# A change to a kernel

A Trainium2 kernel in raw Bass. Each change is traced through the code before it is run; then its result is given, and at the end why.

## The inputs

From the reference program:

~~~python
D_MODEL = 1024
BATCH = 1
SEQ = 512
DEPTH = 1
MIX_WIDTH = D_MODEL
RET_HEADS = 4
RET_DK = MIX_WIDTH // (2 * RET_HEADS)
RET_DV = MIX_WIDTH // (2 * RET_HEADS)
RET_WIDTH = RET_HEADS * RET_DV
RET_CHUNK = 128
DIFF_HEADS = 4
DIFF_DQK = MIX_WIDTH // (4 * DIFF_HEADS)
DIFF_DV = 2 * DIFF_DQK
DIFF_WIDTH = DIFF_HEADS * DIFF_DV
Q_BLOCK = 128
IN_SPLITS = [RET_HEADS * RET_DK, RET_HEADS * RET_DK, RET_WIDTH, RET_WIDTH,
             DIFF_HEADS * 2 * DIFF_DQK, DIFF_HEADS * 2 * DIFF_DQK, DIFF_WIDTH]
IN_COLS = sum(IN_SPLITS)
IN_OFFSETS = [int(o) for o in np.cumsum(IN_SPLITS)[:-1]]
PEER_HEADS = 8
PEER_TOPK = 16
N_KEYS = 128
N_EXPERTS = N_KEYS * N_KEYS
PEER_DQ = 256
PEER_TOKEN_BLOCK = 128
RMS_EPS = 1e-6
NEG_INF = -1e30
CHUNK = 64
EPS = 1e-6
N_HEADS_A = 8
N_KV_A = 2
HEAD_DIM = 64
ROT_DIM = HEAD_DIM // 4
ROPE_THETA = 500000.0
N_IDX_HEADS = 8
IDX_DIM = 32
IDX_ROT_DIM = IDX_DIM // 4
TOPK_MAX = 256
WIDTH_A = N_HEADS_A * HEAD_DIM
N_POOL_GROUPS = 4
def setup_inputs(seed=0):
    out = dict(first_inputs(seed))
    for name, value in second_inputs(seed + 1).items():
        if name != "x":
            out[name + "_2"] = value
    return out
def setup_inputs(seed=0):
    import zlib
    import numpy as np
    out = dict(_drawn_inputs(seed))
    spreads = {}
    factors = {'diff_lambda': 6.481,
     'diff_subln_g': 3.642,
     'norm_ffn_g': 3.312,
     'norm_g_2': 5.734,
     'merge_bias_2': 8.0,
     'q_norm_g_2': 8.0,
     'k_norm_g_2': 8.0}
    for name, (base, spread) in spreads.items():
        noise = np.random.default_rng([zlib.crc32(name.encode()), seed]).standard_normal(out[name].shape)
        drawn = base * np.exp(spread * noise) if base else spread * noise
        out[name] = __import__('jax').numpy.asarray(drawn.astype(out[name].dtype))
    for name, factor in factors.items():
        out[name] = (out[name] * factor).astype(out[name].dtype)
    return out
~~~

## The kernel

This version passes the check below. Parts that the changes do not touch are left out, as marked.

~~~python
from concourse import mybir
import concourse.bass as bass
import numpy as np
F32 = mybir.dt.float32
F32R = mybir.dt.float32r
F16 = mybir.dt.float16
I32 = mybir.dt.int32
U32 = mybir.dt.uint32
ALU = mybir.AluOpType
ACT = mybir.ActivationFunctionType
AX_X = mybir.AxisListType.X
P = 128
T = 512
D = 1024
TT = T // P
# ... lines 16 to 18 left out
NEG = -1e30
# ... lines 20 to 26 left out
IDX_HEADS, IDX_DIM = 8, 32
# ... lines 28 to 32 left out
        self.engine = engine
# ... lines 34 to 37 left out
    def wait_ge(self, semaphore, value):
        if self.passed.get(semaphore.num, 0) < value:
            self.engine.wait_ge(semaphore, value)
            self.passed[semaphore.num] = value
    def step(self, instruction):
        instruction.then_inc(self.own, 1)
        self.steps += 1
        return self.steps
    def settle(self, n=None):
        self.wait_ge(self.own, self.steps if n is None else n)
# ... lines 48 to 50 left out
    def tensor(self, name, shape, dtype):
        size = int(np.prod(shape[1:])) * mybir.dt.size(dtype)
        made = self.nc.alloc_sbuf_tensor_at(name, list(shape), dtype, offset=self.at)
        self.at += (size + 63) // 64 * 64
        return made
def semaphores(nc, names):
    return [nc.alloc_semaphore(name) for name in names.split()]
class Signals:
    def __init__(self, nc):
        self.tensor_step, self.scalar_step, self.vector_step, self.pool_step = semaphores(
            nc, "tensor_step scalar_step vector_step pool_step")
        self.tables_arrived, self.lambda_arrived, self.subln_arrived, self.alibi_arrived, self.decay_arrived = semaphores(
            nc, "tables_arrived lambda_arrived subln_arrived alibi_arrived decay_arrived")
        self.x_arrived = semaphores(nc, "x_arrived0 x_arrived1 x_arrived2 x_arrived3")
        self.weights_arrived = semaphores(nc, "weights_arrived0 weights_arrived1 weights_arrived2")
        self.weights_high, self.weights_low, self.multiplied = semaphores(nc, "weights_high weights_low multiplied")
        (self.norm_squared_act, self.norm_squared_dve, self.norm_mean, self.norm_root, self.norm_scale,
         self.scales_spread, self.turned, self.turned_high, self.turned_low) = semaphores(
            nc, "norm_squared_act norm_squared_dve norm_mean norm_root norm_scale scales_spread turned turned_high turned_low")
        self.evicted_act, self.evicted_dve = semaphores(nc, "evicted_act evicted_dve")
        (self.lambda_summed, self.lambda_powered, self.diff_scored, self.diff_biased, self.diff_negated,
         self.diff_powered, self.diff_softmaxed, self.diff_turned, self.diff_copied, self.diff_multiplied,
         self.diff_head_out) = semaphores(
            nc, "lambda_summed lambda_powered diff_scored diff_biased diff_negated diff_powered diff_softmaxed "
                "diff_turned diff_copied diff_multiplied diff_head_out")
        (self.ret_scored, self.ret_weighted, self.ret_multiplied, self.ret_head_out, self.diff_squared,
         self.ret_squared, self.head_scaled, self.x_added) = semaphores(
            nc, "ret_scored ret_weighted ret_multiplied ret_head_out diff_squared ret_squared head_scaled x_added")
        (self.subkeys_arrived, self.query_act, self.query_dve, self.keys_scored, self.scores_act, self.scores_dve,
         self.gate_shifted, self.gate_powered, self.picked) = semaphores(
            nc, "subkeys_arrived query_act query_dve keys_scored scores_act scores_dve gate_shifted gate_powered picked")
        self.gates_cleared, self.gates_placed = semaphores(nc, "gates_cleared gates_placed")
        self.gates_added = semaphores(nc, " ".join(f"gates_added{i}" for i in range(ADDED)))
        self.picked_turned, self.picked_moved, self.hot_parts, self.gates_built, self.gates_moved, self.gates_stored = semaphores(
            nc, "picked_turned picked_moved hot_parts gates_built gates_moved gates_stored")
        self.u_arrived = semaphores(nc, "u_arrived0 u_arrived1 u_arrived2 u_arrived3")
        self.u_high, self.u_low, self.hidden_summed, self.hidden_out = semaphores(
            nc, "u_high u_low hidden_summed hidden_out")
        self.hidden_stored = semaphores(nc, "hidden_stored0 hidden_stored1 hidden_stored2")
        self.gate_arrived = semaphores(nc, "gate_arrived0 gate_arrived1")
        self.hidden_arrived = semaphores(nc, "hidden_arrived0 hidden_arrived1")
        self.v_arrived = semaphores(nc, "v_arrived0 v_arrived1")
        self.v_high, self.v_low, self.gated, self.gated_high, self.gated_low, self.v_multiplied, self.v_added = semaphores(
            nc, "v_high v_low gated gated_high gated_low v_multiplied v_added")
        self.places_ready, self.row_weighed, self.rows_added = semaphores(nc, "places_ready row_weighed rows_added")
        self.units_arrived = semaphores(nc, "units_arrived0 units_arrived1")
        self.rows_arrived = semaphores(nc, " ".join(f"rows_arrived{i}" for i in range(ROWS)))
        (self.tables_two_arrived, self.rotary_arrived, self.rotary_reduced, self.rotary_ready, self.gains_ready,
         self.last_squared, self.gained_squared) = semaphores(
            nc, "tables_two_arrived rotary_arrived rotary_reduced rotary_ready gains_ready last_squared gained_squared")
# ... lines 101 to 111 stand in the diff
            nc, "b_high b_low a_high_turned a_high a_low gate_moved gate_opened branch_b branch_a combined y_high y_low "
                "out_added out_stored")
class Group:
# ... lines 115 to 119 left out
class WeightStream:
# ... lines 121 to 130 left out
    def add(self, name, weights, columns, token_major, n_banks=4, first_row=0):
        view = weights.rearrange("(k p) c -> p k c", p=P)[:, :, columns[0]:columns[1]]
# ... lines 133 to 135 left out
        for k in range(0, tiles, rows):
            k = (k + first_row) % tiles
            before = self.multiplied_after[-1] if self.chunks else 0
            self.chunks.append((view[:, k:k + rows, :], rows, width))
            self.multiplied_after.append(before + n_banks)
# ... lines 141 to 155 left out
        self.bank = [nc.alloc_psum_tensor(f"bank{i}", [P, BANK], F32) for i in range(8)]
# ... lines 157 to 166 left out
def constants():
# ... lines 168 to 176 left out
    allowed = np.where(key < chunk_end, 0.0, NEG)
# ... lines 178 to 191 left out
        region = Region(nc, (nc.sbuf_base + 63) // 64 * 64)
        self.x = region.tensor("x", [P, TT, D], F32)
        self.ident = region.tensor("ident", [P, P], F32)
# ... lines 195 to 228 left out
    engine.matmul(out, lh, rh, start=first, stop=False)
    engine.matmul(out, lh, rl, start=False, stop=False)
    return engine.matmul(out, ll, rh, start=False, stop=last)
# ... lines 232 to 287 left out
def spread_scales(m, keep, spread, scale, tiles):
    for t in tiles:
        m.dve.engine.tensor_scalar(spread[:, t, :], keep.ident[:, :], scale[:, t:t + 1], None, ALU.mult).then_inc(m.s.scales_spread, 1)
# ... lines 291 to 305 left out
class Mixing:
    def __init__(self, m, keep):
        nc = m.nc
        region = Region(nc, keep.end)
# ... lines 310 to 317 left out
        self.feature, self.token = feature, token
        self.mix = region.tensor("mix", [P, TT, D], F32)
        ret_weights_at = region.at
# ... lines 321 to 326 stand in the diff
        self.lambda_sums = region.tensor("lambda_sums", [P, 4], F32)
        self.lam = self.lambda_sums[:, 0:1]
        self.subln = region.tensor("subln", [P, DIFF_DV], F32)
        self.small = region.tensor("mix_small", [P, 64], F32)
        self.nothing = region.tensor("nothing", [P, CLEARED], F32)
# ... lines 332 to 335 left out
        assert early.at <= early_end
        late = Region(nc, keep.end)
# ... lines 338 to 344 stand in the diff
EVICTED_DVE = {"diff_k": 0, "diff_v": 4, "ret_q": 6, "ret_k": 8, "ret_v": 10}
def evicted(m, name, i):
# ... lines 347 to 369 left out
def mixing_tensor(m, keep, b):
    pe, s = m.pe, m.s
    ident = keep.ident[:, :]
# ... lines 373 to 381 left out
    def score(i):
        h, t = DIFF_ITEMS[i]
# ... lines 384 to 391 left out
    def weigh(i):
        h, t = DIFF_ITEMS[i]
# ... lines 394 to 400 stand in the diff
        h, t = DIFF_ITEMS[i]
        pe.wait_ge(s.diff_copied, i + 1)
        pe.wait_ge(*evicted(m, "diff_v", 2))
        pe.wait_ge(*evicted(m, "diff_v", 3))
        if t == 0:
            m.await_bank(7)
        for j in range(t + 1):
            step = pe.engine.matmul(m.bank[7][:, t * P:t * P + P], b.turned_weights[i % 2][:, j * P:j * P + P],
                                    b.token["diff_v"][:, j, h * P:h * P + P], start=(j == 0), stop=(j == t))
        step.then_inc(s.diff_multiplied, 1)
        if t == TT - 1:
# ... lines 412 to 425 stand in the diff
        for _ in range(DIFF_HEADS + TT):
            yield
# ... lines 428 to 477 left out
def mixing_scalar(m, keep, b):
# ... lines 479 to 483 left out
    act.engine.dma_start(keep.ident[:, :], dram["identity"]).then_inc(s.tables_arrived, 16)
# ... lines 485 to 492 left out
    halves, total, scratch, scale = small_columns(b.small)
    for pair in (0, 2):
        for t in (pair, pair + 1):
            act.wait_ge(s.x_arrived[t], 16)
            act.wait_ge(s.norm_squared_act, t)
            act.engine.activation(b.junks[0][:, :], x[:, t, half_of(0)], ACT.Square,
                                  accum_out=halves[:, 2 * t:2 * t + 1]).then_inc(s.norm_squared_act, 1)
# ... lines 500 to 502 left out
    for k in range(KT):
        act.wait_ge(s.turned, k + 1)
        act.engine.activation(b.h_high[:, k, :], m.bank[k][:, :], ACT.Copy, scale=keep.gains[0][:, k:k + 1]).then_inc(s.turned_high, 1)
    act.engine.dma_start(keep.alibi[:, :], dram["alibi"]).then_inc(s.alibi_arrived, 16)
    act.engine.dma_start(keep.decay[:, :], dram["decay"]).then_inc(s.decay_arrived, 16)
    def evict(name, i, out, source, func=ACT.Copy, scale=1.0):
        act.wait_ge(s.multiplied, m.stream.summed(name, i))
        act.engine.activation(out, source, func, scale=scale).then_inc(s.evicted_act, 1)
    act.wait_ge(s.turned_low, KT)
    project_scalar(m, "diff_q")
    for i in range(4):
        evict("diff_q", i, b.feature["diff_q"][:, i, :], m.bank[i][:, :], scale=DIFF_DQK ** -0.5)
# ... lines 515 to 522 left out
    act.engine.activation(b.lambda_sums[:, 2:4], b.lambda_sums[:, 0:2], ACT.Exp).then_inc(s.lambda_powered, 1)
    heads_out = []
    squared = {0: 0, 4: 0}
    def head_squares(first, h):
        sums = keep.head_scale[:, 4 * first:4 * first + 16]
        for t in range(TT):
            head = b.mix[:, t, (first + h) * P:(first + h) * P + P]
            act.wait_ge(s.diff_squared, squared[0])
            act.wait_ge(s.ret_squared, squared[4])
            act.engine.activation(b.junk[:, :], head, ACT.Square, accum_out=sums[:, 4 * t + h:4 * t + h + 1]).then_inc(
# ... lines 533 to 556 stand in the diff
                    act.wait_ge(s.diff_multiplied, w - 1)
                act.engine.activation(b.turned_weights[w % 2][:, 0:n], m.bank[6][:, 0:n], ACT.Copy).then_inc(s.diff_copied, 1)
                yield
            if 0 <= i - 1 < len(DIFF_ITEMS):
# ... lines 561 to 575 left out
    def retention():
        for h in range(RET_HEADS):
# ... lines 578 to 581 left out
            act.engine.activation(b.mix[:, :, BANK + h * P:BANK + h * P + P], m.bank[out][:, :].rearrange("p (t v) -> p t v", t=TT),
                                  ACT.Copy).then_inc(s.ret_head_out, 1)
# ... lines 584 to 591 left out
    def split_mix(k, bank):
        act.wait_ge(s.turned, KT + k + 1)
        act.engine.activation(b.mix_high[:, k, :], m.bank[bank][:, :], ACT.Copy).then_inc(s.turned_high, 1)
    act.wait_ge(s.multiplied, m.stream.summed("ret_gate", 3))
# ... lines 596 to 605 left out
    halves, total, scratch, scale = small_columns(keep.norm_small)
    for g in range(2):
        project_scalar(m, f"w_out{g}", lambda: next(background, None))
        for t in range(TT):
            act.wait_ge(s.x_added, 4 * g + t + 1)
            act.wait_ge(s.norm_squared_act, 4 + 4 * g + t)
            act.engine.activation(b.ret_weights[:, 0, :], keep.x[:, t, half_of(g)], ACT.Square,
                                  accum_out=halves[:, 2 * t + g:2 * t + g + 1]).then_inc(s.norm_squared_act, 1)
            if g and t % 2:
                rms_scalar(m, NORM_FFN[t // 2], scratch[:, t - 1:t + 1])
def mixing_vector(m, keep, b):
# ... lines 617 to 620 left out
    halves, total, scratch, scale = small_columns(b.small)
    for pair in (0, 2):
        two = slice(pair, pair + 2)
        for t in (pair, pair + 1):
            dve.wait_ge(s.x_arrived[t], 16)
            dve.wait_ge(s.norm_squared_dve, t)
            v.tensor_tensor_reduce(out=b.junks[1][:, :], in0=x[:, t, half_of(1)], in1=x[:, t, half_of(1)], scale=1.0, scalar=0.0,
                                   op0=ALU.mult, op1=ALU.add, accum_out=halves[:, 2 * t + 1:2 * t + 2]).then_inc(s.norm_squared_dve, 1)
# ... lines 629 to 631 left out
        dve.step(v.tensor_tensor(total[:, two], sums[:, :, 0], sums[:, :, 1], ALU.add))
        dve.settle()
        rms_vector(m, NORM_X[pair // 2], total[:, two], scratch[:, two], scale[:, two], D).then_inc(s.norm_scale, 1)
        dve.wait_ge(s.norm_scale, pair // 2 + 1)
        dve.wait_ge(s.tables_arrived, 80)
        spread_scales(m, keep, b.spread, scale, (pair, pair + 1))
    split_weights_vector(m, 0)
    for k in range(KT):
        dve.wait_ge(s.turned_high, k + 1)
        v.scalar_tensor_tensor(out=b.h_low[:, k, :], in0=m.bank[k][:, :], scalar=keep.gains[0][:, k:k + 1],
                               in1=b.h_high[:, k, :].bitcast(F32), op0=ALU.mult, op1=ALU.subtract).then_inc(s.turned_low, 1)
    def evict(name, i, out, source):
        dve.wait_ge(s.multiplied, m.stream.summed(name, i))
# ... lines 645 to 656 left out
    for n in range(2):
        v.tensor_tensor_reduce(out=b.lambda_rows[:, 2 * n, :], in0=b.lambda_rows[:, 2 * n, :], in1=b.lambda_rows[:, 2 * n + 1, :],
                               scale=1.0, scalar=0.0, op0=ALU.mult, op1=ALU.add,
                               accum_out=b.lambda_sums[:, n:n + 1]).then_inc(s.lambda_summed, 1)
    dve.wait_ge(s.lambda_powered, 1)
    dve.step(v.tensor_tensor(b.lam, b.lambda_sums[:, 2:3], b.lambda_sums[:, 3:4], ALU.subtract))
    dve.settle()
    dve.step(v.tensor_scalar(b.lam, b.lam, LAMBDA_INIT, None, ALU.add))
    dve.wait_ge(s.subln_arrived, 16)
    lam_ready = dve.step(v.tensor_scalar(b.subln[:, :], b.subln[:, :], 1.0 - LAMBDA_INIT, None, ALU.mult))
    heads_out = []
# ... lines 668 to 678 stand in the diff
                                   op0=ALU.mult, op1=ALU.add).then_inc(s.diff_biased, 1)
        dve.wait_ge(s.diff_biased, 2 * i + 2)
        dve.step(v.tensor_reduce(top, scores[:, :, 0:n], AX_X, ALU.max))
        dve.settle()
        v.tensor_scalar(top, top, -1.0, None, ALU.mult).then_inc(s.diff_negated, 1)
# ... lines 684 to 690 stand in the diff
        dve.step(v.tensor_scalar(share[:, 1:2], share[:, 1:2], b.lam, None, ALU.mult))
        dve.settle()
        dve.step(v.tensor_scalar(scores[:, 1, 0:n], scores[:, 1, 0:n], share[:, 1:2], None, ALU.mult))
        dve.settle()
        v.scalar_tensor_tensor(out=scores[:, 0, 0:n], in0=scores[:, 0, 0:n], scalar=share[:, 0:1], in1=scores[:, 1, 0:n],
                               op0=ALU.mult, op1=ALU.subtract).then_inc(s.diff_softmaxed, 1)
    def scale_heads(first, nth, factor):
        sums, scratch, scale = (keep.head_scale[:, 32 * n + 4 * first:32 * n + 4 * first + 16] for n in range(3))
        dve.wait_ge(s.ret_squared if first else s.diff_squared, 16)
        dve.step(rms_vector(m, nth, sums, scratch, scale, P))
        dve.settle()
        for t in range(TT):
            for h in range(4):
                head = b.mix[:, t, (first + h) * P:(first + h) * P + P]
                v.scalar_tensor_tensor(out=head, in0=head, scalar=scale[:, 4 * t + h:4 * t + h + 1], in1=factor(h, t),
# ... lines 706 to 718 stand in the diff
                yield
        for _ in range(DIFF_HEADS):
            yield
# ... lines 722 to 730 left out
    def retention():
        dve.wait_ge(s.diff_turned, len(DIFF_ITEMS))
# ... lines 733 to 747 left out
    def split_mix(k, bank):
        dve.wait_ge(s.turned_high, KT + k + 1)
        v.tensor_tensor(b.mix_low[:, k, :], m.bank[bank][:, :], b.mix_high[:, k, :].bitcast(F32), ALU.subtract).then_inc(s.turned_low, 1)
# ... lines 751 to 758 left out
    halves, total, scratch, scale = small_columns(keep.norm_small)
    def next_scales(pair):
# ... lines 761 to 763 left out
        dve.step(v.tensor_tensor(total[:, two], sums[:, :, 0], sums[:, :, 1], ALU.add))
        dve.settle()
        rms_vector(m, NORM_FFN[pair // 2], total[:, two], scratch[:, two], scale[:, two], D).then_inc(s.norm_scale, 1)
        dve.wait_ge(s.norm_scale, 2 + pair // 2 + 1)
        spread_scales(m, keep, b.spread, scale, (pair, pair + 1))
    background = retention_rows()
    for g in range(2):
        project_vector(m, f"w_out{g}", lambda: next(background, None))
        for t in range(TT):
            dve.wait_ge(s.multiplied, m.stream.summed(f"w_out{g}", t))
# ... lines 774 to 787 left out
HOT = 16
BLOCKS = P // HOT
BATCH = 4
# ... lines 791 to 797 stand in the diff
PAUSES = 7
GROUPS = N_KEYS // GROUP
STEPS = N_KEYS // PAIR
# ... lines 801 to 810 left out
class Peer:
    def __init__(self, m, keep):
        nc = m.nc
        region = Region(nc, keep.rows_at)
# ... lines 815 to 820 left out
        region.at = keep.rows_at + 36864
        self.scores_at = region.at
        self.scores = region.tensor("scores", [P, TT, HP, N_KEYS], F32)
# ... lines 824 to 828 left out
        region = Region(nc, after_scores)
        self.work = [region.tensor(f"top_work{i}", [P, 2 * N_KEYS], F32) for i in range(2)]
        self.cand = [region.tensor(f"candidates{i}", [P, PEER_TOPK, PEER_TOPK], F32) for i in range(2)]
        self.top = region.tensor("top", [P, HP, PEER_TOPK], F32)
# ... lines 833 to 841 left out
        self.total = region.tensor("gate_total", [P, 2, PEER_HEADS], F32)
        region = Region(nc, self.scores_at)
# ... lines 844 to 857 left out
        region = Region(nc, self.scores_at)
# ... lines 859 to 981 left out
    for n, (values, work, top, places) in enumerate(pairs):
# ... lines 983 to 985 left out
    for n, (values, work, top, places) in enumerate(pairs):
        dve.settle(rest[n])
        first[n] = dve.step(v.max(top[:, 8:16], work))
    for n, (values, work, top, places) in enumerate(pairs):
# ... lines 990 to 1057 left out
def place(m, keep, p, t):
# ... lines 1059 to 1063 left out
    if t == 0:
        dve.step(v.tensor_tensor(p.place_square[:, :], keep.ident[:, :], keep.counting[:, :], ALU.mult))
# ... lines 1066 to 1076 left out
    dve.step(v.scalar_tensor_tensor(out=both, in0=key2, scalar=float(of_key2), in1=first, op0=ALU.mult, op1=ALU.add))
# ... lines 1078 to 1080 left out
        dve.step(v.scalar_tensor_tensor(out=first, in0=key1, scalar=float(N_KEYS), in1=key2, op0=ALU.mult, op1=ALU.add))
# ... lines 1082 to 1087 left out
def clear_gates(m, b):
    pool, s = m.pool, m.s
    pool.step(pool.engine.memset(b.nothing[:, :], 0.0))
    pool.settle()
# ... lines 1092 to 1098 stand in the diff
    pool, s = m.pool, m.s
    gates = m.dram["gates"].rearrange("a j t -> (a j t)").rearrange("(n a) -> n a", a=1)
    pool.wait_ge(s.gates_cleared, 16 * CLEARINGS)
    def add(t, head):
        pool.wait_ge(s.gates_placed, t + 1)
        if head:
            pool.wait_ge(s.gates_added[t], 16 * PEER_TOPK * head)
        for i in range(head * PEER_TOPK, (head + 1) * PEER_TOPK):
# ... lines 1107 to 1109 left out
    for head in range(PEER_HEADS + ahead):
        if head < PEER_HEADS:
            add(0, head)
        if head >= ahead:
            add(1, head - ahead)
# ... lines 1115 to 1132 left out
def gates_scalar(m, keep, p):
# ... lines 1134 to 1138 left out
    for n in range(BLOCKS):
        for q in range(HOT // BATCH):
            at = n * HOT + q * BATCH
            act.wait_ge(s.gates_built, 4 * n + q + 1)
            act.engine.activation(p.stage[:, :, at:at + BATCH], m.bank[GATE_BANKS[q % 4]][:, :].rearrange("p (t k) -> p k t", t=BATCH),
                                  ACT.Copy, scale=1.0 / GATE_SCALE).then_inc(s.gates_moved, 1)
# ... lines 1145 to 1160 left out
    dve.step(v.scalar_tensor_tensor(out=p.parts[1][:, :], in0=gate[:, :], scalar=GATE_SCALE, in1=p.parts[0][:, :],
                                    op0=ALU.mult, op1=ALU.subtract))
# ... lines 1163 to 1485 left out
A_ITEMS = [(t, h) for t in range(TT) for h in range(A_HEADS)]
COLUMNS = IDX_DIM + IDX_HEADS
ROUNDS = K_SEL // 8
TABLES = 9
# ... lines 1490 to 1500 left out
        self.allowed = outs.tensor("allowed_sb", [P, T], F32)
# ... lines 1502 to 1504 left out
        self.relus = [outs.tensor(f"relu{i}", [P, T], F32) for i in range(2)]
# ... lines 1506 to 1513 left out
        self.top = outs.tensor("index_top", [P, 16], F32)
# ... lines 1515 to 1530 left out
        self.bias = rows.tensor("bias", [P, TT, T], F32)
# ... lines 1532 to 1541 left out
        self.weight = self.kiw[:, :, IDX_DIM:COLUMNS]
# ... lines 1543 to 1548 left out
        self.weights = [weights_region.tensor(f"weights{i}", [P, T], F32) for i in range(2)]
# ... lines 1550 to 1571 left out
        self.highest = self.small[:, 3, 0:32]
        self.total = keep.head_scale[:, 0:len(A_ITEMS)]
# ... lines 1574 to 1589 left out
def index_cost(t):
    return 0.2 + (t + 1) * P / 1000
# ... lines 1592 to 1602 left out
def attention_pieces(prepare, choosing, chosen, score, apply, multiply):
    yield from prepare
    n = len(A_ITEMS)
    for i in range(n + 2):
# ... lines 1607 to 1614 left out
        if 0 <= i - 2 < n:
            multiply(i - 2)
# ... lines 1617 to 1635 left out
            sp.wait_ge(s.out_added, 4 * half + t + 1)
            sp.engine.dma_start(out[t][:, half_of(half)], keep.x[:, t, half_of(half)]).then_inc(s.out_stored, 16)
    sp.wait_ge(s.out_stored, 16 * 2 * TT)
# ... lines 1639 to 1644 stand in the diff
    pool.wait_ge(s.tables_two_arrived, 16 * TABLES)
    for g, window in enumerate(POOL_WINDOWS):
        now, other = w.summing
        pool.settle()
        pool.step(pool.engine.tensor_copy(now[:, 16:16 + T], w.pooled[:, g, :]))
        pool.settle()
        step = 1
        while step < window:
            pool.step(pool.engine.tensor_tensor(other[:, 16:16 + T], now[:, 16:16 + T], now[:, 16 - step:16 + T - step], ALU.add))
            pool.settle()
            now, other = other, now
            step *= 2
        pool.step(pool.engine.tensor_tensor(now[:, 16:16 + 16], now[:, 16:16 + 16], w.pool_start[:, 16 * g:16 * g + 16], ALU.mult))
        pool.step(pool.engine.tensor_scalar(now[:, 32:16 + T], now[:, 32:16 + T], 1.0 / window, None, ALU.mult))
        pool.settle()
        pool.engine.tensor_tensor(w.pooled[:, g, :], now[:, 16:16 + T], w.pooled[:, g, :], ALU.subtract).then_inc(s.pooled, 1)
        pool.wait_ge(s.pooled, g + 1)
def two_tensor(m, keep, w, combining):
    pe, s = m.pe, m.s
    ident = keep.ident[:, :]
# ... lines 1665 to 1691 left out
        step = pe.engine.transpose(m.bank[4][:, t * COLUMNS:(t + 1) * COLUMNS], w.kiw_turned[:, t * P:t * P + P],
                                   ident[0:COLUMNS, 0:COLUMNS])
# ... lines 1694 to 1744 left out
    def score(i):
        t, head = A_ITEMS[i]
# ... lines 1747 to 1757 left out
    def apply(i):
        t, head = A_ITEMS[i]
# ... lines 1760 to 1765 left out
    def multiply(i):
        t, head = A_ITEMS[i]
        pe.wait_ge(s.a_copied, i + 1)
        if head == 0:
            m.await_bank(7)
        group = head // (A_HEADS // KV_HEADS)
        for j in range(t + 1):
            step = pe.engine.matmul(m.bank[7][:, head * HEAD_DIM:(head + 1) * HEAD_DIM], w.turned_weights[i % 2][:, j * P:j * P + P],
                                    w.kvi[:, j, P + group * HEAD_DIM:P + (group + 1) * HEAD_DIM], start=(j == 0), stop=(j == t))
        step.then_inc(s.a_multiplied, 1)
        if head == A_HEADS - 1:
            m.bank_freed[7] = (s.a_head_out, t + 1)
# ... lines 1778 to 1821 left out
def two_scalar(m, keep, w, combining):
# ... lines 1823 to 1842 left out
    def square(t, half):
# ... lines 1844 to 1848 left out
        act.engine.activation(w.squares[n % len(w.squares)][:, :], keep.x[:, t, half_of(half)], ACT.Square,
                              accum_out=w.last[0][:, n:n + 1]).then_inc(s.last_squared, 1)
# ... lines 1851 to 1866 left out
    for k in range(KT):
        act.wait_ge(s.turned, 3 * KT + k + 1)
        act.engine.activation(w.h_high[:, k, :], m.bank[TURN_BANKS[k]][:, :], ACT.Copy, scale=w.both_gains[:, k:k + 1]).then_inc(s.turned_high, 1)
    act.wait_ge(s.turned_low, 4 * KT)
    rms_scalar(m, NORM_RESIDUAL, w.last[2][:, :])
    def gather(name, tensor, pieces, func=ACT.Copy):
        def make(i):
            act.wait_ge(s.multiplied, m.stream.summed(name, i))
# ... lines 1875 to 1877 left out
    act.wait_ge(s.multiplied, m.stream.summed("kiw", 0))
    act.engine.activation(w.kiw_turned, m.bank[KIW_BANK][0:COLUMNS, :], ACT.Copy).then_inc(s.kiw_turned, 1)
    gather("kvi", w.kvi, None)
    act.wait_ge(s.tensor_step, 1)
    act.engine.activation(w.kiw[:, :, :], m.bank[4][:, 0:TT * COLUMNS].rearrange("p (t c) -> p t c", t=TT), ACT.Copy).then_inc(s.kiw_moved, 1)
    def norm_heads(tensor, heads, nth, squared):
# ... lines 1884 to 1889 left out
        sums, scratch, scale = w.norm_columns(heads)
# ... lines 1891 to 1893 left out
    def move(n, out):
        act.wait_ge(s.two_turned, n + 1)
        act.engine.activation(out, m.bank[4 + n % 4][:, :], ACT.Copy).then_inc(s.two_moved, 1)
    def keys_and_index():
# ... lines 1898 to 1900 left out
        for g in range(KV_HEADS):
            for again in range(2):
                act.engine.activation(w.keys_twice[:, :, 2 * g + again, :], w.kvi[:, :, g * 64:g * 64 + 64], ACT.Copy).then_inc(s.keys_twice, 1)
# ... lines 1904 to 1912 left out
        for again in range(4):
            act.engine.activation(w.index_k_four[:, :, again, :], w.kiw[:, :, 0:IDX_DIM], ACT.Copy).then_inc(s.index_four, 1)
# ... lines 1915 to 1917 left out
    def scoring():
        for t in range(1, TT):
            n = (t + 1) * P
# ... lines 1921 to 1929 stand in the diff
        yield from choose_costs(t)[:-1]
        chosen.append(t)
# ... lines 1932 to 1939 left out
            move(TURN_Q + c, w.q_turned[:, c, :])
            yield 0.1
# ... lines 1942 to 1949 stand in the diff
        act.wait_ge(s.a_turned, i + 1)
        if i >= 2:
            act.wait_ge(s.a_multiplied, i - 1)
        act.engine.activation(w.turned_weights[i % 2][:, 0:n], m.bank[6][:, 0:n], ACT.Copy).then_inc(s.a_copied, 1)
# ... lines 1954 to 1961 left out
    act.step(act.engine.activation(w.small[:, 3, 63:64], keep.ident[:, 0:1], ACT.Silu))
# ... lines 1963 to 1965 left out
    def open_gate(branch, i, half, source):
        column = branch * KT + half * 4 + i
        act.engine.activation(w.gate[branch][:, i, :], source, ACT.Sigmoid,
                              bias=w.merge_bias[:, column:column + 1]).then_inc(s.gate_opened, 1)
    def add_branches(half):
        for i in range(4):
            k = 4 * half + i
            act.wait_ge(s.combined, k + 1)
            act.engine.activation(w.y_high[:, k, :], w.gate[0][:, i, :], ACT.Copy).then_inc(s.y_high, 1)
            yield
    for half in range(2):
        for branch in range(2):
            name = f"gate{half}{branch}"
            def empty(i):
                act.wait_ge(s.multiplied, m.stream.summed(name, i))
                if half == 0:
                    act.engine.activation(w.gate[branch][:, i, :], m.bank[i][:, :], ACT.Copy).then_inc(s.gate_moved, 1)
# ... lines 1983 to 1987 left out
        if half == 0:
            for _ in mixes:
                pass
            act.wait_ge(s.index_scored, IDX_HEADS * (TT - 1))
            act.wait_ge(s.mixed, 4)
            for k in range(4):
                act.engine.activation(w.b_high[:, k, :], w.mixed[:, k, :], ACT.Copy).then_inc(s.b_high, 1)
# ... lines 1995 to 1997 left out
        if half == 0:
            for _ in attending:
                pass
            for k in range(4):
                act.wait_ge(s.a_high_turned, k + 1)
                act.engine.activation(w.a_high[:, k, :], m.bank[4 + k][:, :], ACT.Copy).then_inc(s.a_high, 1)
# ... lines 2004 to 2013 left out
def two_vector(m, keep, w, combining):
# ... lines 2015 to 2061 left out
        for halves, total, scratch, scale in (w.last, w.gained):
# ... lines 2063 to 2091 left out
    for k in range(KT):
        dve.wait_ge(s.turned_high, 3 * KT + k + 1)
        v.scalar_tensor_tensor(out=w.h_low[:, k, :], in0=m.bank[TURN_BANKS[k]][:, :], scalar=w.both_gains[:, k:k + 1],
                               in1=w.h_high[:, k, :].bitcast(F32), op0=ALU.mult, op1=ALU.subtract).then_inc(s.turned_low, 1)
# ... lines 2096 to 2105 left out
    def norm_heads(tensor, heads, nth, gain, squared):
        view = tensor.rearrange("p t (h d) -> p t h d", h=heads)
        sums, scratch, scale = w.norm_columns(heads)
# ... lines 2109 to 2124 left out
    def rotate(nth, tensor, heads, pairs, at):
# ... lines 2126 to 2137 left out
        dve.step(v.tensor_tensor(one, parts[0], parts[1], ALU.subtract))
        v.tensor_tensor(two, parts[2], parts[3], ALU.add).then_inc(s.rotated, 1)
    def keys_and_index():
# ... lines 2141 to 2146 left out
        rotate(2, w.kvi[:, :, 256:512], IDX_HEADS, 4, 8)
# ... lines 2148 to 2150 left out
        dve.wait_ge(s.kiw_moved, 1)
        rotate(3, w.kiw[:, :, 0:IDX_DIM], 1, 4, 8)
        v.tensor_scalar(w.weight, w.weight, IDX_DIM ** -0.5 * IDX_HEADS ** -0.5, None, ALU.mult).then_inc(s.index_weight, 1)
        yield 2.5
        yield 2.4
# ... lines 2156 to 2179 stand in the diff
            dve.step(v.max(best, now))
            dve.settle()
            after = w.totals[r % 2][:, 0:n]
            dve.step(v.match_replace(after, best, now, -3e38))
            now = after
            yield costs[r]
        dve.settle()
        dve.step(v.tensor_scalar(now, now, -2e38, NEG, ALU.is_gt, ALU.mult))
        dve.settle()
        v.tensor_tensor(scores, now, w.allowed[:, T - n:T], ALU.add).then_inc(s.bias_ready, 1)
        chosen.append(t)
        yield costs[-1]
    def prepare():
        dve.wait_ge(s.made, MADE["q"] + 4)
        dve.wait_ge(s.gains_ready, 1)
        yield from norm_heads(w.q[:, :, :], A_HEADS, NORM_Q, w.head_gain[:, 0, :], 2)
# ... lines 2196 to 2199 left out
    def score(i):
        t, head = A_ITEMS[i]
        n = (t + 1) * P
        dve.wait_ge(s.a_scored, i + 1)
        if i >= 2:
# ... lines 2205 to 2214 stand in the diff
            return
        inverse = w.total[:, t * 8:t * 8 + 8]
        dve.wait_ge(s.a_powered, i + 1)
        dve.step(v.reciprocal(inverse, inverse))
        dve.settle()
        dve.wait_ge(s.a_multiplied, i + 1)
        v.tensor_tensor(w.q[:, t, :].rearrange("p (h d) -> p h d", h=A_HEADS), m.bank[7][:, :].rearrange("p (h d) -> p h d", h=A_HEADS),
                        inverse.unsqueeze(2).broadcast_to([P, A_HEADS, HEAD_DIM]), ALU.mult).then_inc(s.a_head_out, 1)
        dve.wait_ge(s.a_head_out, t + 1)
        dve.wait_ge(s.made, MADE["z_a"] + 4)
        v.tensor_tensor(w.q[:, t, :], w.q[:, t, :], w.z_a[:, t, :], ALU.mult).then_inc(s.attended, 1)
# ... lines 2226 to 2233 left out
    attending = attention_pieces(prepare(), choosing, chosen, score, lambda i: None, multiply)
# ... lines 2235 to 2240 left out
    def add_branches(half):
        for i in range(4):
            k = 4 * half + i
            dve.wait_ge(s.multiplied, m.stream.summed(f"branch_a{half}", i))
# ... lines 2245 to 2248 left out
            v.tensor_tensor(w.y_low[:, k, :], w.gate[0][:, i, :], w.y_high[:, k, :].bitcast(F32), ALU.subtract).then_inc(s.y_low, 1)
            yield
    for half in range(2):
# ... lines 2252 to 2254 left out
        if half == 0:
            for _ in mixes:
                pass
            for k in range(4):
                dve.wait_ge(s.b_high, k + 1)
                v.tensor_tensor(w.b_low[:, k, :], w.mixed[:, k, :], w.b_high[:, k, :].bitcast(F32), ALU.subtract).then_inc(s.b_low, 1)
# ... lines 2261 to 2263 left out
        if half == 0:
            for _ in attending:
                pass
            for k in range(4):
                dve.wait_ge(s.a_high, k + 1)
                v.tensor_tensor(w.a_low[:, k, :], m.bank[4 + k][:, :], w.a_high[:, k, :].bitcast(F32), ALU.subtract).then_inc(s.a_low, 1)
        for i in range(4):
            dve.wait_ge(s.multiplied, m.stream.summed(f"branch_b{half}", i))
# ... lines 2272 to 2422 left out
~~~

## The check

Each version is built for the chip and then run in the instruction-level simulator with its race detector on. The run must end, and the outputs must be finite and agree with the reference within bounds. A version can fail by a data race, a semaphore race, a deadlock, NaN or inf, wrong values, a read of memory that it has not written, or a refusal by the build. The simulator fills memory that was never written with NaN and refuses most reads of bytes that still belong to an earlier tile.

## Change 1, to the kernel above

~~~diff
--- before.py
+++ after.py
@@ -101,11 +101,11 @@
         (self.made, self.kiw_turned, self.kiw_moved, self.heads_squared, self.rotated, self.keys_twice, self.index_four, self.two_turned, self.two_moved, self.index_weight) = semaphores(
             nc, "made kiw_turned kiw_moved heads_squared rotated keys_twice index_four "
                 "two_turned two_moved index_weight")
-        (self.index_scored, self.index_relu, self.index_added, self.bias_ready) = semaphores(
-            nc, "index_scored index_relu index_added bias_ready")
-        (self.a_scored, self.a_biased, self.a_negated, self.a_powered, self.a_turned, self.a_copied,
+        (self.index_scored, self.index_relu, self.index_weighed, self.index_added, self.index_summed, self.bias_ready) = semaphores(
+            nc, "index_scored index_relu index_weighed index_added index_summed bias_ready")
+        (self.a_scored, self.a_biased, self.a_powered, self.a_turned, self.a_copied,
          self.a_multiplied, self.a_head_out, self.attended) = semaphores(
-            nc, "a_scored a_biased a_negated a_powered a_turned a_copied a_multiplied a_head_out attended")
+            nc, "a_scored a_biased a_powered a_turned a_copied a_multiplied a_head_out attended")
         self.pooled, self.mixed_summed, self.mixed = semaphores(nc, "pooled mixed_summed mixed")
         (self.b_high, self.b_low, self.a_high_turned, self.a_high, self.a_low, self.gate_moved, self.gate_opened,
          self.branch_b, self.branch_a, self.combined, self.y_high, self.y_low, self.out_added, self.out_stored) = semaphores(
@@ -321,6 +321,7 @@
         self.ret_weights = region.tensor("ret_weights", [P, 4, T], F32)
         self.scores = [region.tensor(f"diff_scores{i}", [P, 2, T], F32) for i in range(2)]
         self.scores.append(Region(nc, ret_weights_at).tensor("diff_scores2", [P, 2, T], F32))
+        self.scores.append(region.tensor("diff_scores3", [P, 2, T], F32))
         self.turned_weights = [region.tensor(f"diff_turned{i}", [P, T], F32) for i in range(2)]
         self.junk = region.tensor("junk_head", [P, P], F32)
         self.lambda_rows = region.tensor("lambda_rows", [P, 4, DIFF_DQK], F32)
@@ -338,7 +339,7 @@
         self.mix_high = late.tensor("mix_high", [P, KT, T], F32R)
         self.mix_low = late.tensor("mix_low", [P, KT, T], F32R)
     def weigh_columns(self, i):
-        base = 32 + 8 * (i % 3)
+        base = 24 + 8 * (i % 4)
         return (self.small[:, base + 2 * n:base + 2 * n + 2] for n in range(3))
 DIFF_ITEMS = [(h, t) for h in range(DIFF_HEADS) for t in range(TT)]
 EVICTED_ACT = {"diff_q": 0, "diff_k": 4, "diff_v": 8, "ret_q": 10, "ret_k": 12, "ret_v": 14, "ret_gate": 16}
@@ -394,7 +395,7 @@
         pe.wait_ge(s.diff_softmaxed, i + 1)
         m.await_bank(6)
         for j in range(t + 1):
-            step = pe.engine.transpose(m.bank[6][:, j * P:j * P + P], b.scores[i % 3][:, 0, j * P:j * P + P], ident)
+            step = pe.engine.transpose(m.bank[6][:, j * P:j * P + P], b.scores[i % 4][:, 0, j * P:j * P + P], ident)
         step.then_inc(s.diff_turned, 1)
         m.bank_freed[6] = (s.diff_copied, i + 1)
     def multiply(i):
@@ -412,14 +413,14 @@
             m.bank_freed[7] = (s.diff_head_out, h + 1)
             heads_out.append(h)
     def attention():
-        for i in range(len(DIFF_ITEMS) + 3):
+        for i in range(len(DIFF_ITEMS) + 4):
             if i < len(DIFF_ITEMS):
                 score(i)
                 yield
+            if 0 <= i - 4 < len(DIFF_ITEMS):
+                multiply(i - 4)
             if 0 <= i - 3 < len(DIFF_ITEMS):
-                multiply(i - 3)
-            if 0 <= i - 2 < len(DIFF_ITEMS):
-                weigh(i - 2)
+                weigh(i - 3)
                 yield
             if 0 <= i - 1 < len(DIFF_ITEMS):
                 yield
@@ -533,24 +534,24 @@
                 s.ret_squared if first else s.diff_squared, 1)
             squared[first] += 1
     def attention():
-        for i in range(len(DIFF_ITEMS) + 3):
+        for i in range(len(DIFF_ITEMS) + 4):
             if i < len(DIFF_ITEMS):
                 h, t = DIFF_ITEMS[i]
                 n = (t + 1) * P
-                scores, (top, total, share) = b.scores[i % 3], b.weigh_columns(i)
+                scores, (top, total, share) = b.scores[i % 4], b.weigh_columns(i)
                 act.wait_ge(s.diff_negated, i + 1)
                 for half in range(2):
                     act.engine.activation(scores[:, half, 0:n], scores[:, half, 0:n], ACT.Exp, bias=top[:, half:half + 1],
                                           accum_out=total[:, half:half + 1]).then_inc(s.diff_powered, 1)
                 yield
-            if 0 <= i - 3 < len(DIFF_ITEMS) and DIFF_ITEMS[i - 3][1] == TT - 1:
-                h = DIFF_ITEMS[i - 3][0]
-                act.wait_ge(s.diff_multiplied, i - 3 + 1)
+            if 0 <= i - 4 < len(DIFF_ITEMS) and DIFF_ITEMS[i - 4][1] == TT - 1:
+                h = DIFF_ITEMS[i - 4][0]
+                act.wait_ge(s.diff_multiplied, i - 4 + 1)
                 act.engine.activation(b.mix[:, :, h * P:h * P + P], m.bank[7][:, :].rearrange("p (t v) -> p t v", t=TT),
                                       ACT.Copy).then_inc(s.diff_head_out, 1)
                 heads_out.append(h)
-            if 0 <= i - 2 < len(DIFF_ITEMS):
-                w = i - 2
+            if 0 <= i - 3 < len(DIFF_ITEMS):
+                w = i - 3
                 n = (DIFF_ITEMS[w][1] + 1) * P
                 act.wait_ge(s.diff_turned, w + 1)
                 if w >= 2:
@@ -668,11 +669,11 @@
     def score(i):
         h, t = DIFF_ITEMS[i]
         n = (t + 1) * P
-        scores, (top, total, share) = b.scores[i % 3], b.weigh_columns(i)
+        scores, (top, total, share) = b.scores[i % 4], b.weigh_columns(i)
         for half in range(2):
             dve.wait_ge(s.diff_scored, 2 * i + half + 1)
-            if i >= 3:
-                dve.wait_ge(s.diff_turned, i - 2)
+            if i >= 4:
+                dve.wait_ge(s.diff_turned, i - 3)
             dve.wait_ge(s.alibi_arrived, 16)
             v.scalar_tensor_tensor(out=scores[:, half, 0:n], in0=keep.alibi[:, T - P - t * P:T],
                                    scalar=2.0 ** (-8.0 * (h + 1) / DIFF_HEADS), in1=m.bank[4 + half][:, 0:n],
@@ -684,7 +685,7 @@
     def subtract(i):
         h, t = DIFF_ITEMS[i]
         n = (t + 1) * P
-        scores, (top, total, share) = b.scores[i % 3], b.weigh_columns(i)
+        scores, (top, total, share) = b.scores[i % 4], b.weigh_columns(i)
         dve.wait_ge(s.diff_powered, 2 * i + 2)
         dve.step(v.reciprocal(share, total))
         dve.settle()
@@ -706,13 +707,13 @@
                                        op0=ALU.mult, op1=ALU.mult).then_inc(s.head_scaled, 1)
             yield
     def attention():
-        for i in range(len(DIFF_ITEMS) + 3):
+        for i in range(len(DIFF_ITEMS) + 4):
             if i < len(DIFF_ITEMS):
                 score(i)
                 yield
-            if 0 <= i - 3 < len(DIFF_ITEMS) and DIFF_ITEMS[i - 3][1] == TT - 1:
+            if 0 <= i - 4 < len(DIFF_ITEMS) and DIFF_ITEMS[i - 4][1] == TT - 1:
                 heads_out.append(i)
-            if 0 <= i - 2 < len(DIFF_ITEMS):
+            if 0 <= i - 3 < len(DIFF_ITEMS):
                 yield
             if 0 <= i - 1 < len(DIFF_ITEMS):
                 subtract(i - 1)
@@ -791,7 +792,7 @@
 TWO = 2
 GATE_SCALE = 2.0 ** 15
 STORES = 8
-CLEARED, CLEARINGS = 2048, 16
+CLEARED, CLEARINGS = 1024, 32
 FIRST_ROW = 3
 GROUP = 4
 PAIR = 2
@@ -1092,7 +1093,7 @@
     keys = N_KEYS // CLEARINGS
     assert keys * TA == CLEARED
     for i in range(CLEARINGS):
-        pool.wait_ge(s.multiplied, 8 * (i + 1))
+        pool.wait_ge(s.multiplied, 4 * (i + 1))
         part = m.dram["gates"][:, i * keys:(i + 1) * keys, :].rearrange("a j t -> a (j t)")
         pool.engine.dma_start(part, b.nothing[:, :]).then_inc(s.gates_cleared, 16)
 def add_gates(m, p):
@@ -1639,6 +1640,16 @@
 def two_pool(m, w):
     pool, s = m.pool, m.s
     pool.wait_ge(s.turned_low, 4 * KT)
+    pool.wait_ge(s.tables_two_arrived, 16 * TABLES)
+    for t in range(2, TT):
+        n = (t + 1) * P
+        total = w.bias[:, t, 0:n]
+        for head in range(IDX_HEADS):
+            item = IDX_HEADS * (t - 2) + head
+            pool.wait_ge(s.index_weighed, item + 1)
+            if head:
+                pool.wait_ge(s.index_summed, item)
+            pool.engine.tensor_tensor(total, w.relus[head % 2][:, 0:n], total if head else w.allowed[:, T - n:T], ALU.add).then_inc(s.index_summed, 1)
     for buffer in w.summing:
         pool.step(pool.engine.memset(buffer[:, 0:16], 0.0))
     pool.wait_ge(s.made, MADE["u_b"] + 4)
@@ -1921,9 +1932,16 @@
             for head in range(IDX_HEADS):
                 item = IDX_HEADS * (t - 1) + head
                 act.wait_ge(s.index_scored, item + 1)
-                if item >= 2:
+                if item >= IDX_HEADS + 2:
+                    act.wait_ge(s.index_summed, item - IDX_HEADS - 1)
+                elif item >= 2:
                     act.wait_ge(s.index_added, item - 1)
                 act.engine.activation(w.relus[head % 2][:, 0:n], m.bank[INDEX_BANKS[head % 4]][:, 0:n], ACT.Relu).then_inc(s.index_relu, 1)
+                if t > 1:
+                    relu = w.relus[head % 2][:, 0:n]
+                    act.wait_ge(s.index_relu, item + 1)
+                    act.wait_ge(s.index_weight, 1)
+                    act.engine.activation(relu, relu, ACT.Copy, scale=w.weight[:, t, head:head + 1]).then_inc(s.index_weighed, 1)
                 yield index_cost(t)
     chosen = [0]
     def choosing_keys(t):
@@ -1942,8 +1960,8 @@
     def score(i):
         t, head = A_ITEMS[i]
         weights = w.weights[i % 2][:, 0:(t + 1) * P]
-        act.wait_ge(s.a_negated, i + 1)
-        act.engine.activation(weights, weights, ACT.Exp, bias=w.highest[:, i:i + 1], accum_out=w.total[:, i:i + 1]).then_inc(s.a_powered, 1)
+        act.wait_ge(s.a_biased, i + 1)
+        act.engine.activation(weights, weights, ACT.Exp, bias=w.highest[:, i:i + 1], scale=-1.0, accum_out=w.total[:, i:i + 1]).then_inc(s.a_powered, 1)
     def apply(i):
         t, head = A_ITEMS[i]
         n = (t + 1) * P
@@ -2156,24 +2174,27 @@
     def first_bias():
         v.tensor_copy(w.bias[:, 0, 0:P], w.allowed[:, T - P:T]).then_inc(s.bias_ready, 1)
     def scoring():
-        for t in range(1, TT):
-            n = (t + 1) * P
-            total = w.bias[:, t, 0:n]
+        n = 2 * P
+        total = w.bias[:, 1, 0:n]
+        for head in range(IDX_HEADS):
+            dve.wait_ge(s.index_weight, 1)
+            dve.wait_ge(s.index_relu, head + 1)
+            if head:
+                dve.wait_ge(s.index_added, head)
+            v.scalar_tensor_tensor(out=total, in0=w.relus[head % 2][:, 0:n], scalar=w.weight[:, 1, head:head + 1],
+                                   in1=total if head else w.allowed[:, T - n:T], op0=ALU.mult, op1=ALU.add).then_inc(s.index_added, 1)
+            yield index_cost(1)
+        for t in range(2, TT):
             for head in range(IDX_HEADS):
-                item = IDX_HEADS * (t - 1) + head
-                dve.wait_ge(s.index_weight, 1)
-                dve.wait_ge(s.index_relu, item + 1)
-                if head:
-                    dve.wait_ge(s.index_added, item)
-                v.scalar_tensor_tensor(out=total, in0=w.relus[head % 2][:, 0:n], scalar=w.weight[:, t, head:head + 1],
-                                       in1=total if head else w.allowed[:, T - n:T], op0=ALU.mult, op1=ALU.add).then_inc(s.index_added, 1)
                 yield index_cost(t)
     chosen = [0]
     def choosing_keys(t):
         n = (t + 1) * P
         costs = choose_costs(t)
         scores = now = w.bias[:, t, 0:n]
-        dve.wait_ge(s.index_added, IDX_HEADS * t)
+        dve.wait_ge(s.index_added, IDX_HEADS)
+        if t > 1:
+            dve.wait_ge(s.index_summed, IDX_HEADS * (t - 1))
         for r in range(ROUNDS):
             best = w.top[:, 8 * (r % 2):8 * (r % 2) + 8]
             dve.settle()
@@ -2205,10 +2226,8 @@
             dve.wait_ge(s.a_turned, i - 1)
         dve.wait_ge(s.bias_ready, t + 1)
         highest = w.highest[:, i:i + 1]
-        v.tensor_tensor_reduce(out=w.weights[i % 2][:, 0:n], in0=m.bank[4 + i % 2][:, 0:n], in1=w.bias[:, t, 0:n], scale=1.0,
-                               scalar=-3e38, op0=ALU.add, op1=ALU.max, accum_out=highest).then_inc(s.a_biased, 1)
-        dve.wait_ge(s.a_biased, i + 1)
-        v.tensor_scalar(highest, highest, -1.0, None, ALU.mult).then_inc(s.a_negated, 1)
+        v.tensor_tensor_reduce(out=w.weights[i % 2][:, 0:n], in0=m.bank[4 + i % 2][:, 0:n], in1=w.bias[:, t, 0:n], scale=-1.0,
+                               scalar=3e38, op0=ALU.add, op1=ALU.min, accum_out=highest).then_inc(s.a_biased, 1)
     def multiply(i):
         t, head = A_ITEMS[i]
         if head < A_HEADS - 1:
~~~

### Trace

1. Hunks in order.
- Semaphores: `index_weighed` and `index_summed` added, `a_negated` removed.
- `diff_scores3` [P,2,T] (4096 B per partition) added after `ret_weights`.
- `weigh_columns` base moves from `32 + 8 * (i % 3)` to `24 + 8 * (i % 4)`.
- PE, ACT and DVE diff attention: ring 4, weigh lag 3, multiply lag 4.
- `CLEARED, CLEARINGS` becomes 1024, 32; the clear wait becomes `4 * (i + 1)`.
- `two_pool`: Pool sums index scores for t = 2, 3.
- ACT `scoring`: new waits, and an in-place weighting Copy for t > 1.
- ACT and DVE `score`: negated weights, `ALU.min`, Exp with `scale=-1.0`.
- DVE `scoring` keeps only t = 1; `choosing_keys` waits on both sums.

2. Semaphores and space. Two names are added and one removed, and both new names appear in the tuple and in the string in the same order. `diff_scores3` adds 4096 B; `nothing` falls from 2048·4 = 8192 B to 4096 B in the same `region`. The end of the region therefore does not move; the tensors between them shift by 4 KiB. `early` is laid out in lines left out.

3. Small columns. Bases are 24, 32, 40, 48, six columns each, so the last column is 53 of 64. Could 24 hit the norm columns of `small_columns(b.small)`? The layout is left out; `halves` needs 8 and the other three 4 each, 20 in all. Even with wider strides, those columns serve the first norm, whose `spread_scales` feeds the transposes and projections that precede any `diff_scored`. An overlap would be dead data.

4. Ring of scores. DVE `score(4)` writes buffer 0 after `dve.wait_ge(s.diff_turned, 1)`, so item 0 is transposed. `score(15)` waits for 12, so item 11 (buffer 3) is transposed. Half 1 is last read by `subtract`, whose `diff_softmaxed` precedes that `weigh`. `top` of item i is read by ACT's Exp, covered by `diff_powered` before `subtract(i)`; `share` by the same `diff_turned` chain. The columns are safe.

5. Can the longer lag lock up? PE at i=3 issues `score(3)`, then `weigh(0)` needing `diff_softmaxed` 1, which DVE gives at its iteration 1. At i=4, PE `score(4)` needs the banks freed by DVE item 3, which has no turned wait; DVE `score(4)` needs `diff_turned` 1 from PE iteration 3. In the middle, DVE `score(10)` needs item 6 turned, PE iteration 9, which needs `subtract(6)`, DVE iteration 7, the banks freed by DVE item 8, and ACT's copy of item 5, all earlier. At i=19, only `multiply(15)` remains, needing ACT's copy of w = 15 at i=18. No cycle.

6. `turned_weights` and bank 7. ACT copy w = i−3 waits `diff_multiplied` w−1, that is items up to w−2; PE has issued `multiply(i-4)` = w−1 before `weigh(i-3)`. Bank 7: at i=7, ACT waits `diff_multiplied` 4 for item 3 and evicts head 0; PE `multiply(4)` at i=8 awaits `diff_head_out` 1. Item 3's copy came at ACT's i=6. Each engine still makes 48 yields for 16 items in the same slot order. `diff_scores2` still lies over `ret_weights`, and retention waits `diff_turned` 16.

7. Clearing. keys = 128/32 = 4; the old constants give TA = 2048/8 = 256, so 4·256 = 1024 and the assert holds. The last wait is 4·32 = 128, the same as 8·16. `add_gates` uses `16 * CLEARINGS` = 512. The parts are disjoint key ranges covering 128 keys.

8. ACT `scoring`, relus ring of 2. Items 8 and 9 wait `index_added` 7 and 8, so DVE is finished with items 6 and 7. Item 10 waits `index_summed` 10−8−1 = 1: Pool's first sum, item 8, is finished. Item 23 waits 14, so Pool's index 13, item 21, is finished; same buffer. The in-place Copy waits `index_relu` item+1, which orders it after the Relu on the same engine. Its `scale` is a [P,1] fp32 column, the same form as `scale=keep.gains[0][:, k:k + 1]`, and `index_weight` is awaited first.

9. Pool sums. For t=2, head 0: waits `index_weighed` 1, reads `w.relus[0]` and `w.allowed` (after `tables_two_arrived`), writes `bias[:, 2, 0:384]`. Head h waits `index_summed` h, so the running total has landed; the Trainium skill warns that consecutive Pool instructions are no barrier, and this wait covers that. For t=3, head 0: item 8, waits `index_weighed` 9, writes a different row. All operands are SBUF, legal for GpSimd. Total: relu·weight plus sum, as before.

10. `choosing_keys`: t=1 needs `index_added` 8, the number DVE now makes. t=2 needs `index_summed` 8, t=3 needs 16; Pool makes 16. Its later overwrite of `scores` follows those waits.

11. Could Pool's new place ahead of pooling deadlock? Pool's sums need ACT items 8 to 23; ACT needs PE scores, DVE's t=1 sums and Pool itself. Pooling comes afterwards. A cycle needs an engine that waits for pooled data before its last index score. The order of `mixes` against `scoring` is in lines left out. ACT's printed `act.wait_ge(s.index_scored, IDX_HEADS * (TT - 1))` stands beside `s.mixed`, which fits scoring issued by then, but does not settle the order. No printed line forms a cycle.

12. Softmax sign. Before: out = s+b, accum = max, then negated. Now out = −(s+b) if `scale` multiplies the result of op0, accum = min from 3e38 = −max. ACT computes exp(−1·(−(s+b)) − max), correct; masked entries become +1e30, are ignored by min, and give exp of about −1e30 = 0. If `scale` touched only one operand, values would be wrong. The earlier call sites use scale 1.0, so they do not decide this.

13. Removed waits. `a_negated` had its ACT wait replaced by `a_biased` i+1, raised by the instruction that writes both weights and `highest`. DVE no longer reads `highest`, so dropping its own `a_biased` wait leaves nothing uncovered. `weights[i % 2]` is still guarded by `dve.wait_ge(s.a_turned, i - 1)`. No printed line still uses `a_negated`.

14. Weighing. Counts, rings and spaces agree wherever printed. The riskiest new access is ACT's overwrite of `w.relus[head % 2]` while Pool may read it; `act.wait_ge(s.index_summed, item - IDX_HEADS - 1)` closes it. Residual doubt lies in Pool's order ahead of pooling (a hang) and in the meaning of `scale=-1.0` (wrong values). The forecast is a pass.

Verdict before the run: it passes the check (chance of passing: 80 in 100).

### Result

The version passed the check. It also gave the right result on a Trainium2 chip.

## Why change 1 passed

A near version was refused by the build:

~~~text
AssertionError: tensor_tensor_reduce: (op0=subtract, op1=min) has no custom-DVE op; supported combos are [('add', 'add'), ('add', 'max'), ('add', 'min'), ('mult', 'add'), ('mult', 'max'), ('subtract', 'max')]
  line 278, in project_vector: between()
  line 1584, in pieces: spare[0] -= next(work, 0)
  line 1611, in attention_pieces: score(i)
  line 2212, in score: v.tensor_tensor_reduce(out=w.weights[i % 2][:, 0:n], in0=w.bias[:, t, 0:n], in1=m.bank[4 + i % 2][:, 0:n], scale=1.0,
~~~

From that version to this one (the hunks that bear on the fault; 4 others are left out):

~~~diff
--- before.py
+++ after.py
@@ -2168,7 +2173,17 @@
         yield 2.4
     def first_bias():
-        v.tensor_scalar(w.bias[:, 0, 0:P], w.allowed[:, T - P:T], -1.0, None, ALU.mult).then_inc(s.bias_ready, 1)
+        v.tensor_copy(w.bias[:, 0, 0:P], w.allowed[:, T - P:T]).then_inc(s.bias_ready, 1)
     def scoring():
-        for t in range(1, TT):
+        n = 2 * P
+        total = w.bias[:, 1, 0:n]
+        for head in range(IDX_HEADS):
+            dve.wait_ge(s.index_weight, 1)
+            dve.wait_ge(s.index_relu, head + 1)
+            if head:
+                dve.wait_ge(s.index_added, head)
+            v.scalar_tensor_tensor(out=total, in0=w.relus[head % 2][:, 0:n], scalar=w.weight[:, 1, head:head + 1],
+                                   in1=total if head else w.allowed[:, T - n:T], op0=ALU.mult, op1=ALU.add).then_inc(s.index_added, 1)
+            yield index_cost(1)
+        for t in range(2, TT):
             for head in range(IDX_HEADS):
                 yield index_cost(t)
@@ -2189,7 +2206,7 @@
             yield costs[r]
         dve.settle()
-        dve.step(v.tensor_scalar(now, now, -2e38, -NEG, ALU.is_gt, ALU.mult))
-        dve.settle()
-        v.tensor_tensor(scores, now, w.allowed[:, T - n:T], ALU.subtract).then_inc(s.bias_ready, 1)
+        dve.step(v.tensor_scalar(now, now, -2e38, NEG, ALU.is_gt, ALU.mult))
+        dve.settle()
+        v.tensor_tensor(scores, now, w.allowed[:, T - n:T], ALU.add).then_inc(s.bias_ready, 1)
         chosen.append(t)
         yield costs[-1]
@@ -2210,6 +2227,6 @@
         dve.wait_ge(s.bias_ready, t + 1)
         highest = w.highest[:, i:i + 1]
-        v.tensor_tensor_reduce(out=w.weights[i % 2][:, 0:n], in0=w.bias[:, t, 0:n], in1=m.bank[4 + i % 2][:, 0:n], scale=1.0,
-                               scalar=3e38, op0=ALU.subtract, op1=ALU.min, accum_out=highest).then_inc(s.a_biased, 1)
+        v.tensor_tensor_reduce(out=w.weights[i % 2][:, 0:n], in0=m.bank[4 + i % 2][:, 0:n], in1=w.bias[:, t, 0:n], scale=-1.0,
+                               scalar=3e38, op0=ALU.add, op1=ALU.min, accum_out=highest).then_inc(s.a_biased, 1)
     def multiply(i):
         t, head = A_ITEMS[i]
~~~

The easiest place to break is the attention score. DVE must hand ACT minus the maximum without the removed `tensor_scalar`. The line that keeps it right is `scale=-1.0, scalar=3e38, op0=ALU.add, op1=ALU.min`: it stores −(s+b) and accumulates the minimum, which is minus the maximum. ACT then applies `scale=-1.0` with `bias=w.highest[:, i:i + 1]`.

The near version reached the same sign with `op0=ALU.subtract, op1=ALU.min` over a stored negated bias. The build refused it at `score(i)`: `(op0=subtract, op1=min) has no custom-DVE op`. The deciding rule comes from that message, whose list holds `('add', 'min')` and `('subtract', 'max')` but not subtract with min. The kernel before the change used `ALU.add, ALU.max`, also on it.

The sign moved with the operator. `first_bias` copies `w.allowed` again, and `choosing_keys` ends with `NEG` and `ALU.add`, so the bias is plain and `scale=-1.0` negates the sum once.

The index sums are ordered too: ACT reuses a relu buffer after `act.wait_ge(s.index_summed, item - IDX_HEADS - 1)`, so item 10 waits for Pool's sum of item 8. The near version's DVE `scoring` made no sums; where it made them is not printed, the message does not name it, and whether the rest of that version would pass was not run.

The trace in hindsight. The forecast was right. Step 12 decided it, with step 13 for the removed waits: it derived that the output is −(s+b) and the accumulator minus the maximum, "if `scale` multiplies the result of op0". It left that meaning open, and did not ask whether add with min exists as an op pair; the correct result settles the first and the successful build the second. Step 11's doubt about Pool's order, resting on left-out lines, is settled too: no hang. Steps 2 and 3 also touched left-out layout. Recounted: 4·32 = 128 = 8·16; item 23 waits 14, Pool's item 21; the last small column is 53.

To carry over. When a sign is folded into a fused `tensor_tensor_reduce`, check that the exact (op0, op1) pair is on the builder's supported list, and follow the sign through the stored bias, the accumulator's start value and the consumer's scale.
